# A change to a kernel

A Trainium2 kernel in Tile. Each change is traced through the code before it is run; then its result is given, and at the end why.

## The inputs

From the reference program:

~~~python
D_MODEL = 1024
BATCH = 1
SEQ = 256
DEPTH = 2
MEM_LEN = 256
D_FF = 2816
LN_EPS = 1e-5
RMS_EPS = 1e-6
ROPE_THETA = 10000.0
DEEPNORM_ALPHA = (2 * DEPTH) ** 0.25
DEEPNORM_BETA = (8 * DEPTH) ** -0.25
Q_BLOCK = 128
NEG_INF = -1e30
N_BRANCHES = 4
GMLP_CHUNK = 128
GMLP_GROUPS = 4
GMLP_WIDTH = 512
GMLP_GROUP_DIM = GMLP_WIDTH // GMLP_GROUPS
CONV_WIDTH = 512
CONV_K = 3
MLA_HEADS = 8
MLA_Q_RANK = 256
MLA_KV_RANK = 128
MLA_NOPE = 64
MLA_ROPE = 32
MLA_V = 64
NSA_HEADS = 8
NSA_KV_GROUPS = 2
NSA_HPG = NSA_HEADS // NSA_KV_GROUPS
NSA_DIM = 64
NSA_KV_WIDTH = NSA_KV_GROUPS * NSA_DIM
CMP_BLOCK = 32
CMP_STRIDE = 16
SLC_BLOCK = 64
SLC_TOPK = 8
WINDOW = 512
XATTN_HEADS = 4
XATTN_DIM = 128
IN_SPLITS = (GMLP_WIDTH, GMLP_WIDTH,
             CONV_WIDTH, CONV_WIDTH, CONV_WIDTH,
             MLA_Q_RANK, MLA_KV_RANK, MLA_ROPE,
             NSA_HEADS * NSA_DIM) + (NSA_KV_WIDTH,) * 6 + (NSA_HEADS * 3,) + (D_MODEL,) * N_BRANCHES
IN_WIDTH = sum(IN_SPLITS)
~~~

The reference program's inputs, by name, type and shape:

~~~text
x: float32 [1, 256, 1024]
mem: float32 [1, 256, 1024]
ffn1_w1: float32 [2, 1024, 2816]
ffn1_w3: float32 [2, 1024, 2816]
ffn1_w2: float32 [2, 2816, 1024]
ln1_g: float32 [2, 1024]
ln1_b: float32 [2, 1024]
w_in: float32 [2, 1024, 8376]
b_in: float32 [2, 8376]
gmlp_ln_g: float32 [2, 512]
gmlp_ln_b: float32 [2, 512]
gmlp_ws: float32 [2, 4, 128, 128]
gmlp_bs: float32 [2, 4, 128]
gmlp_wout: float32 [2, 512, 1024]
conv_w: float32 [2, 3, 512]
conv_wout: float32 [2, 512, 1024]
mla_qnorm_g: float32 [2, 256]
mla_kvnorm_g: float32 [2, 128]
mla_wuq: float32 [2, 256, 768]
mla_wukv: float32 [2, 128, 1024]
mla_wout: float32 [2, 512, 1024]
nsa_pe_k: float32 [2, 32, 64]
nsa_pe_v: float32 [2, 32, 64]
nsa_wcmp_k: float32 [2, 32, 64, 64]
nsa_wcmp_v: float32 [2, 32, 64, 64]
nsa_wout: float32 [2, 512, 1024]
w_o: float32 [2, 1024, 1024]
ln2_g: float32 [2, 1024]
ln2_b: float32 [2, 1024]
xattn_wq: float32 [2, 1024, 512]
xattn_wk: float32 [2, 1024, 512]
xattn_wv: float32 [2, 1024, 512]
xattn_wo: float32 [2, 512, 1024]
ln3_g: float32 [2, 1024]
ln3_b: float32 [2, 1024]
ffn2_w1: float32 [2, 1024, 2816]
ffn2_w3: float32 [2, 1024, 2816]
ffn2_w2: float32 [2, 2816, 1024]
ln4_g: float32 [2, 1024]
ln4_b: float32 [2, 1024]
~~~

## The kernel

This version passes the check below. Parts that the changes do not touch are left out, as marked.

~~~python
import math
from contextlib import ExitStack
import numpy as np
import concourse.bass as bass
import concourse.tile as tile
from concourse import mybir
F32 = mybir.dt.float32
F32R = mybir.dt.float32r
I32 = mybir.dt.int32
AF = mybir.ActivationFunctionType
ALU = mybir.AluOpType
AX = mybir.AxisListType
PSUM = bass.MemoryType.PSUM
P = 128
D = 1024
SEQ = 256
MEM = 256
DEPTH = 2
FF = 2816
LN_EPS = 1e-5
RMS_EPS = 1e-6
ALPHA = (2 * DEPTH) ** 0.25
NEG = -1e30
NT = SEQ // P
KD = D // P
HEADS = 8
NCMP = 15
SPLITS = [("u", 512), ("v", 512), ("cb", 512), ("cc", 512), ("ch", 512), ("qlat", 256), ("kvlat", 128),
          ("krope", 32), ("nq", 512), ("nkc", 128), ("nvc", 128), ("nks", 128), ("nvs", 128), ("nkw", 128),
          ("nvw", 128), ("ngate", 24), ("ga", 1024), ("gb", 1024), ("gc", 1024), ("gd", 1024)]
OFF = {}
_o = 0
for _n, _w in SPLITS:
    OFF[_n] = (_o, _o + _w)
    _o += _w
IN_WIDTH = _o
def _in_columns():
    r = lambda n: np.arange(*OFF[n])
    nq = r("nq").reshape(2, 4, 64).transpose(1, 0, 2).reshape(-1)
    gate = r("ngate").reshape(2, 4, 3)
    gate = np.concatenate([gate[:, :, 0].T.reshape(-1), gate[:, :, 1].reshape(-1), gate[:, :, 2].reshape(-1)])
    groups = [("za", [nq]), ("zb", [r("nks"), r("nkw"), r("nkc"), r("nvc")]),
              ("zc", [r("qlat"), r("kvlat"), r("krope")]), ("zd", [r("nvs"), r("nvw"), gate]),
              ("v", [r("v")]), ("u", [r("u")]), ("cc", [r("cc")]), ("ch", [r("ch")]), ("cb", [r("cb")]),
              ("ga", [r("ga")]), ("gb", [r("gb")]), ("gc", [r("gc")]), ("gd", [r("gd")])]
    cols, where, o = [], {}, 0
    for n, parts in groups:
        c = np.concatenate(parts)
        where[n] = (o, len(c))
        cols.append(c)
        o += len(c)
    return np.concatenate(cols), where
IN_COLS, ZW = _in_columns()
TURNED = ("u", "cc", "ch", "cb")
BCOLS = np.concatenate([np.arange(ZW[n][0], ZW[n][0] + 512) for n in TURNED])
WOUT_ROWS = np.arange(512).reshape(2, 4, 64).transpose(1, 0, 2).reshape(-1)
def _rope(pos, dim):
    inv = np.float32(10000.0) ** (-(np.arange(0, dim, 2, dtype=np.float32) / np.float32(dim)))
    ang = pos.astype(np.float32)[:, None] * inv[None, :].astype(np.float32)
    c, s = np.cos(ang), np.sin(ang)
    return np.concatenate([c, c], -1), np.concatenate([-s, s], -1)
def _constants():
    parts, where, o = [], {}, 0
    def put(name, a):
        nonlocal o
        a = np.asarray(a, np.float32)
        full = np.zeros((P, int(np.prod(a.shape[1:]))), np.float32)
        full[: a.shape[0]] = a.reshape(a.shape[0], -1)
        where[name] = (o, full.shape[1])
        parts.append(full)
        o += full.shape[1]
    i = np.arange(P)
    put("ident", np.eye(P))
    put("mhalf", np.full((P, 1), -0.5))
    put("cmask", np.where(i[None, :] <= i[:, None], 0.0, NEG))
    put("tri", i[:, None] <= i[None, :])
    pos = np.arange(SEQ)
    for nm, dim in (("rm", 32), ("rn", 64)):
        c, s = _rope(pos, dim)
        put(nm + "c", c.reshape(NT, P, dim).transpose(1, 0, 2))
        put(nm + "s", s.reshape(NT, P, dim).transpose(1, 0, 2))
    end = np.arange(NCMP) * 16 + 31
    valid = (end[None, :] <= pos[:, None]).reshape(NT, P, NCMP).transpose(1, 0, 2)
    put("cmpmask", np.where(valid, 0.0, NEG))
    put("cmpvalid", valid)
    sel = np.zeros((94, 4, 2, NCMP))
    for g in range(2):
        for n in range(NCMP):
            sel[64 + g * NCMP + n, :, g, n] = 1.0
    put("sel", sel)
    blk = np.zeros((4, 2, NCMP, 4, 2))
    for j in range(4):
        for g in range(2):
            blk[j, g, :, j, g] = 1.0
    put("blk", blk.reshape(120, 8))
    bd = np.zeros((2, 64, 2, NCMP))
    bd[0, :, 0] = 1.0
    bd[1, :, 1] = 1.0
    put("bd", bd.reshape(P, 30))
    c, s = _rope(np.tile(end, 2), 64)
    put("rcc", c)
    put("rcs", s)
    return np.concatenate(parts, 1), where
CONSTS, CW = _constants()
WEIGHTS = ["ffn1_w1", "ffn1_w3", "ffn1_w2", "w_in", "gmlp_wout", "conv_wout", "mla_wuq", "mla_wukv", "mla_wout",
           "nsa_wout", "w_o", "xattn_wq", "xattn_wk", "xattn_wv", "xattn_wo", "ffn2_w1", "ffn2_w3", "ffn2_w2"]
WSHAPE = {"ffn1_w1": (D, FF), "ffn1_w3": (D, FF), "ffn1_w2": (FF, D), "w_in": (D, IN_WIDTH),
          "gmlp_wout": (512, D), "conv_wout": (512, D), "mla_wuq": (256, 768), "mla_wukv": (128, 1024),
          "mla_wout": (512, D), "nsa_wout": (512, D), "w_o": (D, D), "xattn_wq": (D, 512), "xattn_wk": (D, 512),
          "xattn_wv": (D, 512), "xattn_wo": (512, D), "ffn2_w1": (D, FF), "ffn2_w3": (D, FF), "ffn2_w2": (FF, D)}
WTOTAL = DEPTH * sum(a * b for a, b in WSHAPE.values())
ROWS = {"ln1_g": D, "ln1_b": D, "ln2_g": D, "ln2_b": D, "ln3_g": D, "ln3_b": D, "ln4_g": D, "ln4_b": D,
        "b_in": IN_WIDTH, "gmlp_ln_g": 512, "gmlp_ln_b": 512, "gmlp_bs": 512, "mla_qnorm_g": 256, "mla_kvnorm_g": 128}
ROW_OFF = {}
# ... lines 115 to 118 left out
ROW_TOTAL = _o
SMALL = {"ws": 512, "bcol": 16, "cw": 12, "pek": 16, "pev": 16, "wck": 1024, "wcv": 1024}
SM_OFF = {}
# ... lines 122 to 125 left out
SM_TOTAL = _o
BRANCHES = (("a", "gmlp_wout"), ("b", "conv_wout"), ("d", "nsa_wout"), ("c", "mla_wout"))
RAW_BUFS = 4
RING_BUFS = 8
SA_BUFS = 24
SF_BUFS = 17
ORDERS = ["lunNcM12".replace("Nc", "cN"), "nlucNM12", "nclu1NM2", "nlc1uNM2", "lnuc1N2M", "nlc1NuM2", "l1uncNM2", "lnc1uMN2"]
ORDER = 5
POOLB = "bd"
MPRI = 600
X1PRI = 800
WPRI = 400
DEFER = 3
WARM = 10
class Build:
    def __init__(self, ctx, tc, aps):
# ... lines 142 to 144 left out
        pool = lambda n, **k: ctx.enter_context(tc.tile_pool(name=n, bufs=1, **k))
        self.p = pool("p")
        self.ps = pool("ps", space=PSUM)
# ... lines 148 to 150 left out
        self.cst = self.p.tile([P, CONSTS.shape[1] - P], F32, name="cst")
        self.ident = self.p.tile([P, P], F32, name="ident")
        self.xh = self.p.tile([P, NT, KD, P], F32R, name="xh")
        self.xl = self.p.tile([P, NT, KD, P], F32R, name="xl")
    def nm(self, s):
        self.uid += 1
        return f"{s}_{self.uid}"
    def c(self, name, rows=P):
        o, w = CW[name]
        o -= P
        return self.cst[:rows, o:o + w]
    def s(self, name, cols=512, dt=F32):
        t = self.p.tile([P, 512], dt, name=self.nm(name), tag="s" + self.stream,
                        bufs=SA_BUFS if self.stream == "a" else SF_BUFS)
        return t[:, :cols] if cols != 512 else t
    def tiny(self, name, cols=1, dt=F32):
        t = self.p.tile([P, 16], dt, name=self.nm(name), tag="tiny" + self.stream, bufs=24 if self.stream == "a" else 16)
        return t[:, :cols]
    def par(self, name, cols):
        return self.p.tile([P, cols], F32, name=self.nm(name), tag="par_" + name, bufs=1)
    def acc(self):
        return self.ps.tile([P, 512], F32, name=self.nm("acc"), tag="acc", bufs=3)
    def oacc(self):
        return self.ps.tile([P, 512], F32, name=self.nm("oacc"), tag="oacc", bufs=1)
    def tr(self):
        if self.stream == "f":
            return self.acc()
        return self.ps.tile([P, 512], F32, name=self.nm("tr"), tag="tr", bufs=2)
    def att(self):
        return self.ps.tile([P, 512], F32, name=self.nm("att"), tag="att", bufs=2)
    def row(self, name, l, o, w, dst):
        base = l * ROW_TOTAL + ROW_OFF[name] + o
        self.nc.sync.dma_start(dst, self.a["rows"][0:1, base:base + w].to_broadcast([P, w]))
    def small(self, name, l, dst, c0=0, w=None):
        w = w or SMALL[name]
        o = l * SM_TOTAL + SM_OFF[name] + c0
        self.nc.sync.dma_start(dst, self.a["small"][:, o:o + w])
    def unit(self, W, l, k0, nk, c0, w):
        nc = self.nc
        self.plan.append((W, l, k0, nk, c0, w))
        n = nk * w
        with self.tc.high_priority(offset=WPRI):
            src = self.a["wflat"][self.woff:self.woff + P * n].rearrange("(p f) -> p f", p=P)
            self.woff += P * n
            kp = max(1, 1024 // w)
            steps = [(k, min(kp, nk - k)) for k in range(0, nk, kp)]
            if self.woff == P * n:
                steps = [(0, 1), (1, 1)] + steps[1:]
            pieces = {}
            for k, kn in steps:
                m = kn * w
                raw = self.p.tile([P, 1024], F32, name=self.nm("raw"), tag="raw", bufs=RAW_BUFS)
                nc.sync.dma_start(raw[:, :m], src[:, k * w:k * w + m])
                hi = self.p.tile([P, 1024], F32R, name=self.nm("wh"), tag="wh", bufs=RING_BUFS)
                lo = self.p.tile([P, 1024], F32R, name=self.nm("wl"), tag="wl", bufs=RING_BUFS)
                nc.scalar.copy(hi[:, :m], raw[:, :m])
                nc.vector.tensor_sub(lo[:, :m], raw[:, :m], hi[:, :m])
                for i in range(kn):
                    pieces[k + i] = hi, lo, i
        def get(k, n0, n1):
            hi, lo, r = pieces[k]
            return hi[:, r * w + n0:r * w + n1], lo[:, r * w + n0:r * w + n1]
        return nk, get
    def mm3(self, out, ah, al, bh, bl, start, stop):
        mm = self.nc.tensor.matmul
        mm(out, ah, bh, start=start, stop=False, skip_group_check=True)
        mm(out, ah, bl, start=False, stop=False, skip_group_check=True)
        mm(out, al, bh, start=False, stop=stop, skip_group_check=True)
    def cols(self, W, l, c0, w, kt):
        nk = min(kt, max(1, 2048 // w))
        if w == 416 or w == 280:
            nk = 4
        ks = list(range(0, kt, nk))
        return [self.unit(W, l, k, e - k, c0, w) for k, e in zip(ks, ks[1:] + [kt])]
    def group(self, out, src, units, n0, n1):
        kt = sum(u[0] for u in units)
        i = 0
        for nk, get in units:
            for k in range(nk):
                ah, al = src(i)
                bh, bl = get(k, n0, n1)
                self.mm3(out, ah, al, bh, bl, i == 0, i == kt - 1)
                i += 1
                if i == DEFER:
                    self.flush()
    def flush(self, all=False):
        while self.later:
            self.later.pop(0)()
            if not all:
                break
    def split(self, ps, hi, lo, scale=1.0):
        nc = self.nc
        if scale == 1.0:
            nc.scalar.copy(hi, ps)
            nc.vector.tensor_sub(lo, ps, hi)
        else:
            nc.scalar.activation(hi, ps, AF.Copy, scale=scale)
            nc.vector.scalar_tensor_tensor(lo, ps, scale, hi, op0=ALU.mult, op1=ALU.subtract)
    def pair(self, name, src):
        h, lo = self.s(name + "h", dt=F32R), self.s(name + "l", dt=F32R)
        self.split(src, h, lo)
        return h, lo
    def transposes(self, srcs, rows=P, part=P):
        t = self.tr()
        for i, s in enumerate(srcs):
            self.nc.tensor.transpose(t[:rows, i * part:(i + 1) * part], s, self.ident[:part, :part])
        return t
    def big(self, t):
        return self.xh[:, t], self.xl[:, t]
    def both(self, k):
        return self.xh[:, :, k, :], self.xl[:, :, k, :]
    def to_xT(self, t, x, scale=1.0):
        h, lo = self.big(t)
        for q in range(2):
            ps = self.transposes([x[:, (4 * q + i) * P:(4 * q + i + 1) * P] for i in range(4)])
            pv = ps.rearrange("p (k t) -> p k t", k=4)
            self.split(pv, h[:, 4 * q:4 * q + 4, :], lo[:, 4 * q:4 * q + 4, :], scale)
        return lambda k: (h[:, k, :], lo[:, k, :])
    def rstd(self, var, scale, eps):
        nc = self.nc
        y, v = self.tiny("rstd"), self.tiny("var")
        nc.vector.tensor_scalar(v, var, scale, eps, op0=ALU.mult, op1=ALU.add)
        nc.gpsimd.tensor_tensor(y, v, self.c("mhalf"), op=ALU.pow)
        return y
    def stats(self, x, n):
        nc = self.nc
        h = n // 512
        st = self.p.tile([P, 2, 6], F32, name=self.nm("st"), tag="st", bufs=4)
        for i in range(h):
            nc.vector.bn_stats(st[:, i, :], x[:, i * 512:(i + 1) * 512])
        mv = self.tiny("mv", 2)
        nc.vector.bn_aggr(mv, st[:, :h, :])
        return mv
    def ln_params(self, which, l):
        nc = self.nc
        g = self.p.tile([P, D], F32, name=self.nm("lng"), tag="lng", bufs=1)
        b = self.p.tile([P, D], F32, name=self.nm("lnb"), tag="lnb", bufs=1)
        self.row(f"ln{which}_g", l, 0, D, g)
        self.row(f"ln{which}_b", l, 0, D, b)
        return g, b
    def layer_norm(self, t, accs, g, b, last=False):
        with self.tc.high_priority():
            return self._layer_norm(t, accs, g, b, last)
    def _layer_norm(self, t, accs, g, b, last):
        nc = self.nc
        x = self.x[t]
        st = self.p.tile([P, 2, 6], F32, name=self.nm("st"), tag="st", bufs=4)
# ... lines 298 to 360 left out
                def back(h=h, hh=hh, hl=hl, w=w):
                    ps = self.transposes([h[:, i * P:(i + 1) * P] for i in range(w // P)])
                    self.split(ps[:, :w], hh, hl)
                self.later.append(back)
        g, b = self.ln_params(lnw, l)
        def src(t, k):
            return tuple(z[:, (k % 4) * P:(k % 4 + 1) * P] for z in hT[t, k // 4])
        out = self.wide(w2, l, FF // P, src, (1,) * 8 + (3,))
        self.xT = [self.layer_norm(t, out[t], g, b, last) for t in range(NT)]
    def z(self, l, names, evac):
# ... lines 371 to 377 left out
        for t in range(NT):
            for n, w, u, bias in us:
                a = self.acc()
                self.group(a[:, :w], self.xT[t], u, 0, w)
                evac(n, t, a[:, :w], bias)
    def turned(self, W, l, c0, evac, src, units=None):
        us = units or self.cols(W, l, c0, 512, KD)
        for b in range(2):
            a = self.acc()
            for f in range(2):
                i = 0
                for nk, get in us:
                    for k in range(nk):
                        o = (2 * b + f) * P
                        self.mm3(a[:, f * SEQ:(f + 1) * SEQ], *get(k, o, o + P), *src(i), i == 0, i == KD - 1)
                        i += 1
                        if i == DEFER:
                            self.flush()
            evac(b, a)
    def rope(self, out, x, cos, sin, heads, half, rows=P):
        nc = self.nc
        n = heads * 2 * half
        t1, t2 = self.s("r1", n)[:rows], self.s("r2", n)[:rows]
        v1 = t1.rearrange("p (h d) -> p h d", h=heads)
        v2 = t2.rearrange("p (h d) -> p h d", h=heads)
        bc = lambda a: a[:, None, :].to_broadcast([rows, heads, a.shape[1]])
        nc.vector.tensor_mul(v1, x, bc(cos))
        nc.vector.tensor_mul(v2[:, :, :half], x[:, :, half:], bc(sin[:, :half]))
        nc.vector.tensor_mul(v2[:, :, half:], x[:, :, :half], bc(sin[:, half:]))
        nc.vector.tensor_add(out, v1, v2)
    def softmax(self, ps, heads, keys, scale, mask_at, gate=None):
        nc = self.nc
        n = heads * keys
        v = ps[:, :n].rearrange("p (h k) -> p h k", h=heads)
        if mask_at is not None:
            m = self.c("cmask")[:, None, :].to_broadcast([P, heads, P])
            nc.vector.tensor_add(v[:, :, mask_at:mask_at + P], v[:, :, mask_at:mask_at + P], m)
        mx = self.tiny("mx", heads)
        nc.vector.reduce_max(mx, v, axis=AX.X)
        nm = self.tiny("nm", heads)
        nc.vector.tensor_scalar(nm, mx, -scale, None, op0=ALU.mult)
        e = self.s("e", n)
        sm = self.tiny("sm", heads)
        for h in range(heads):
            nc.scalar.activation(e[:, h * keys:(h + 1) * keys], ps[:, h * keys:(h + 1) * keys], AF.Exp,
                                 bias=nm[:, h:h + 1], scale=scale, accum_out=sm[:, h:h + 1])
        r = self.tiny("r", heads)
        nc.vector.reciprocal(r, sm)
        if gate is not None:
            r2 = self.tiny("rg", heads)
            nc.vector.tensor_mul(r2, r, gate)
            r = r2
        ev = e.rearrange("p (h k) -> p h k", h=heads)
        nc.vector.tensor_mul(ev, ev, r[:, :, None].to_broadcast([P, heads, keys]))
        return e
    def attention(self, t, qT, kT, vT, scale, start, last, place, side, gate=None):
        nc = self.nc
        nk = (t + 1) * P
        per = 512 // nk
        banks = [0, 4] if t == 0 else [0, 4, 2, 6]
        for b in range(0, len(banks), 2):
            pair = banks[b:b + 2]
            pss = [self.att() for _ in pair]
            for i in range(per):
                for s in range(t + 1):
                    for h0, ps in zip(pair, pss):
                        nc.tensor.matmul(ps[:, i * nk + s * P:i * nk + (s + 1) * P], qT(h0 + i), kT(h0 + i, s),
                                         start=True, stop=True, skip_group_check=True)
            pTs = []
            for h0, ps in zip(pair, pss):
                e = self.softmax(ps, per, nk, scale, t * P, None if gate is None else gate[:, h0:h0 + per])
                pt = self.transposes([e[:, i * P:(i + 1) * P] for i in range(4)])
                pTs.append(self.s("pT"))
                nc.scalar.copy(pTs[-1], pt)
            jobs = [(h0 + i, s, pT[:, (i * (t + 1) + s) * P:(i * (t + 1) + s + 1) * P])
                    for h0, pT in zip(pair, pTs) for s in range(t + 1) for i in range(per)]
            sides = [[j for j in jobs if side(j[0]) == x] for x in range(2)]
            for h, s, p in (j for two in zip(*sides) for j in two):
                nc.tensor.matmul(place(h), vT(h, s), p, start=s == 0 and start(h), stop=last and s == t,
                                 skip_group_check=True)
    def nsa_prepare(self, S):
        nc = self.nc
        qT, kT, gate = {}, {}, {}
        for t in range(NT):
            q = S["za", t]
            qv = q.rearrange("p (h d) -> p h d", h=8)
            self.rope(qv, qv, self.c("rnc").rearrange("p (t d) -> p t d", t=NT)[:, t],
                      self.c("rns").rearrange("p (t d) -> p t d", t=NT)[:, t], 8, 32)
            k = S["zb", t]
            kv = k[:, :256].rearrange("p (h d) -> p h d", h=4)
            self.rope(kv, kv, self.c("rnc").rearrange("p (t d) -> p t d", t=NT)[:, t],
                      self.c("rns").rearrange("p (t d) -> p t d", t=NT)[:, t], 4, 32)
            ps = self.transposes([q[:, j * P:(j + 1) * P] for j in range(4)])
            qT[t] = self.s("qT")
            nc.scalar.copy(qT[t], ps)
            ps = self.transposes([k[:, j * P:(j + 1) * P] for j in range(2)])
            kT[t] = self.s("kT", 256)
            nc.scalar.copy(kT[t], ps[:, :256])
            gt = self.p.tile([P, 24], F32, name=self.nm("gate"), tag="gate", bufs=2)
            nc.scalar.activation(gt, S["zd", t][:, 256:280], AF.Tanh, scale=0.5)
            nc.vector.tensor_scalar(gt, gt, 0.5, 0.5, op0=ALU.mult, op1=ALU.add)
            gate[t] = gt
        return qT, kT, gate
    def nsa_attention(self, S, qT, kT, gate, kc, vrep):
        nc = self.nc
        scale = 64 ** -0.5
        o = {}
        for t in range(NT):
            ob = self.oacc()
            qv = qT[t].rearrange("p (j t) -> p j t", j=4)
            obv = ob.rearrange("p (j t) -> p j t", j=4)
            hq = lambda h: qv[(h // 4) * 64:(h // 4) * 64 + 64, h % 4, :]
            place = lambda h: obv[(h // 4) * 64:(h // 4) * 64 + 64, h % 4, :]
            for br in range(2):
                hk = lambda h, s: kT[s][(h // 4) * 64:(h // 4) * 64 + 64, br * P:(br + 1) * P]
                hv = lambda h, s: S["zd", s][:, br * P + (h // 4) * 64:br * P + (h // 4) * 64 + 64]
                self.attention(t, hq, hk, hv, scale, lambda h: br == 0 and h % 4 == 0, False, place,
                               lambda h: h // 4, gate[t][:, 8 + 8 * br:16 + 8 * br])
            ps = self.att()
            for j in range(4):
                nc.tensor.matmul(ps[:, j * 30:(j + 1) * 30], qv[:, j, :], kc, start=True, stop=True,
                                 skip_group_check=True)
            v = ps[:, :120].rearrange("p (h n) -> p h n", h=8)
            cm = self.c("cmpmask").rearrange("p (t n) -> p t n", t=NT)[:, t][:, None, :].to_broadcast([P, 8, NCMP])
            cv = self.c("cmpvalid").rearrange("p (t n) -> p t n", t=NT)[:, t][:, None, :].to_broadcast([P, 8, NCMP])
            e = self.s("ec", 120)
            ev = e.rearrange("p (h n) -> p h n", h=8)
            nc.vector.tensor_add(ev, v, cm)
            mx = self.tiny("mx", 8)
            nc.vector.reduce_max(mx, ev, axis=AX.X)
            nc.vector.tensor_sub(ev, ev, mx[:, :, None].to_broadcast([P, 8, NCMP]))
            nc.scalar.activation(e, e, AF.Exp, scale=scale)
            sm = self.tiny("sm", 8)
# ... lines 511 to 525 left out
    def compress(self, S):
        nc = self.nc
        parts = []
        for i, (nmw, nmp) in enumerate((("wck", "pek"), ("wcv", "pev"))):
            pe = S[nmp]
            kc = self.s("kc2")
            kv = kc.rearrange("p (g t) -> p g t", g=2)
            ps = self.tr()
            pv = ps.rearrange("p (g t) -> p g t", g=2)
            for t in range(NT):
                for g in range(2):
                    src = S["zb", t][:, 256 + i * P + g * 64:256 + i * P + (g + 1) * 64]
                    for par in range(2):
                        nc.tensor.matmul(pv[par * 64:(par + 1) * 64, g, t * P:(t + 1) * P], src, self.ident,
                                         start=True, stop=True, skip_group_check=True)
            nc.scalar.copy(kv[:64], pv[:64])
            nc.scalar.copy(kv[64:, :, :SEQ - 1], pv[64:, :, 1:])
            kcp = self.s("kcp", 480)
            kpv = kcp.rearrange("p (l g n) -> p l g n", l=16, g=2)
            for g in range(2):
                b = kv[:, g, :]
                src = bass.AP(tensor=b.tensor, offset=b.offset, ap=[b.ap[0], [2, 16], [16, NCMP]])
                nc.vector.tensor_add(kpv[:, :, g, :], src, pe[:, :, None].to_broadcast([P, 16, NCMP]))
            parts.append((kcp, S[nmw]))
        po = self.att()
        for k in range(16):
            for i, (kcp, w) in enumerate(parts):
                nc.tensor.matmul(po[64 * i:64 * i + 30, :64], kcp[:, k * 30:(k + 1) * 30],
                                 w[k // 8][:, k % 8 * 64:(k % 8 + 1) * 64], start=k == 0, stop=k == 15,
                                 skip_group_check=True)
        c = self.s("cmp", P)
        kr = self.s("kraw", 64)[:30]
        nc.scalar.copy(kr, po[:30, :64])
        nc.scalar.copy(c[64:94, :64], po[64:94, :64])
        cv = c[:30].rearrange("p (u d) -> p u d", u=2)
        self.rope(cv[:, 0:1, :], kr[:, None, :], self.c("rcc", 30), self.c("rcs", 30), 1, 32, rows=30)
        nc.vector.tensor_copy(cv[:, 1, :], cv[:, 0, :])
        pt = self.tr()
        nc.tensor.transpose(pt[:, :30], c[:30], self.ident[:30, :30])
        kcT = self.s("kcT", 30)
        nc.vector.tensor_mul(kcT, pt[:, :30], self.c("bd"))
        pr = self.tr()
        nc.tensor.matmul(pr[:120, :64], self.c("sel", 94)[64:], c[64:94, :64], start=True, stop=True,
                         skip_group_check=True)
        vr = self.s("vrep")[:120]
        nc.vector.tensor_mul(vr.rearrange("p (h d) -> p h d", h=8),
                             pr[:120, None, :64].to_broadcast([120, 8, 64]),
                             self.c("blk", 120)[:, :, None].to_broadcast([120, 8, 64]))
        return kcT, vr
    def mla_latents(self, S):
        nc = self.nc
        qg = S["qg"]
        latT = {}
        kpe = {}
        for t in range(NT):
            z = S["zc", t]
            sq = self.s("sq", 384)
            ss = self.tiny("ss", 2)
            for i, (a, b) in enumerate(((0, 256), (256, 384))):
                nc.scalar.activation(sq[:, a:b], z[:, a:b], AF.Square, accum_out=ss[:, i:i + 1])
                r = self.rstd(ss[:, i:i + 1], 1.0 / (b - a), RMS_EPS)
                nc.vector.scalar_tensor_tensor(z[:, a:b], z[:, a:b], r, qg[:, a:b], op0=ALU.mult, op1=ALU.mult)
            ps = self.transposes([z[:, i * P:(i + 1) * P] for i in range(3)])
            h, lo = self.s("lh", 384, F32R), self.s("ll", 384, F32R)
            self.split(ps[:, :384], h, lo)
            latT[t] = (h, lo)
            kp = self.s("kpe", 32)
            self.rope(kp[:, None, :], z[:, None, 384:416], self.c("rmc").rearrange("p (t d) -> p t d", t=NT)[:, t],
                      self.c("rms").rearrange("p (t d) -> p t d", t=NT)[:, t], 1, 16)
            kpe[t] = kp
        return latT, kpe
    def mla_up(self, l, latT, kpe):
        nc = self.nc
        uq = self.unit("mla_wuq", l, 0, 2, 0, 768)
        ukv = self.unit("mla_wukv", l, 0, 1, 0, 1024)
        qT, kT, V = {}, {}, {}
        for t in range(NT):
            h, lo = latT[t]
            cos = self.c("rmc").rearrange("p (t d) -> p t d", t=NT)[:, t]
            sin = self.c("rms").rearrange("p (t d) -> p t d", t=NT)[:, t]
            V[t] = self.s("mv")
            for half in range(2):
                a = self.att()
                self.group(a[:, :384], lambda k: (h[:, k * P:(k + 1) * P], lo[:, k * P:(k + 1) * P]), [uq],
                           half * 384, half * 384 + 384)
                q = self.s("mq", 384)
                nc.scalar.copy(q, a[:, :384])
                qv = q.rearrange("p (h d) -> p h d", h=4)
                self.rope(qv[:, :, 64:], qv[:, :, 64:], cos, sin, 4, 16)
                ps = self.transposes([qv[:, i, :] for i in range(4)], rows=96)
                qT[t, half] = self.s("mqT")[:96]
                nc.scalar.copy(qT[t, half], ps[:96])
                a = self.att()
                self.group(a, lambda k: (h[:, 256:], lo[:, 256:]), [ukv], half * 512, half * 512 + 512)
                av = a.rearrange("p (h d) -> p h d", h=4)
                k = self.s("mk", 384)
                kv = k.rearrange("p (h d) -> p h d", h=4)
                nc.scalar.copy(kv[:, :, :64], av[:, :, :64])
                nc.vector.tensor_copy(V[t].rearrange("p (h d) -> p h d", h=8)[:, half * 4:half * 4 + 4, :],
                                      av[:, :, 64:])
                nc.vector.tensor_copy(kv[:, :, 64:], kpe[t][:, None, :].to_broadcast([P, 4, 32]))
                ps = self.transposes([kv[:, i, :] for i in range(4)], rows=96)
                kT[t, half] = self.s("mkT")[:96]
                nc.scalar.copy(kT[t, half], ps[:96])
        return qT, kT, V
    def mla_attention(self, qT, kT, V):
        nc = self.nc
        o = {}
        for t in range(NT):
            ob = self.oacc()
            obv = ob.rearrange("p (j t) -> p j t", j=4)
            sl = lambda h: slice((h % 4) * P, (h % 4 + 1) * P)
            self.attention(t, lambda h: qT[t, h // 4][:, sl(h)], lambda h, s: kT[s, h // 4][:, sl(h)],
                           lambda h, s: V[s][:, h * 64:(h + 1) * 64], 96 ** -0.5, lambda h: h < 2, True,
                           lambda h: obv[(h % 2) * 64:(h % 2) * 64 + 64, h // 2, :], lambda h: h % 2)
            o[t] = self.pair("oC", ob)
        return o
    def gmlp(self, l, S):
        nc = self.nc
        g, b, ws, bs = S["gg"], S["gb"], S["ws"], S["bs"]
        wv = ws.rearrange("p (g t) -> p g t", g=4)
        nc.vector.tensor_mul(wv, wv, self.c("tri")[:, None, :].to_broadcast([P, 4, P]))
        out = {}
        for t in range(NT):
            v = S["v", t]
            mv = self.stats(v, 512)
            r = self.rstd(mv[:, 1:2], 1.0, LN_EPS)
            nc.vector.scalar_tensor_tensor(v, v, mv[:, 0:1], g, op0=ALU.subtract, op1=ALU.mult)
            nc.vector.scalar_tensor_tensor(v, v, r, b, op0=ALU.mult, op1=ALU.add)
        sp = {}
        def spatial(j):
            ps = self.acc()
            for i in range(2):
                f = 2 * j + i
                for t in range(NT):
                    nc.tensor.matmul(ps[:, (i * NT + t) * P:(i * NT + t + 1) * P], S["v", t][:, f * P:(f + 1) * P],
                                     ws[:, f * P:(f + 1) * P], start=True, stop=True, skip_group_check=True)
            sp[j] = self.s("sp")
            r = bs[:, j * 2 * P:(j + 1) * 2 * P].rearrange("p (i q) -> p i q", i=2)
            nc.vector.tensor_add(sp[j].rearrange("p (i t q) -> p i t q", i=2, t=NT),
                                 ps.rearrange("p (i t q) -> p i t q", i=2, t=NT),
                                 r[:, :, None, :].to_broadcast([P, 2, NT, P]))
        def gated(j, a):
            for i in range(2):
                sl = slice(i * SEQ, (i + 1) * SEQ)
                nc.vector.scalar_tensor_tensor(sp[j][:, sl], a[:, sl], self.bias("u", 2 * j + i), sp[j][:, sl],
                                               op0=ALU.add, op1=ALU.mult)
            out[j] = self.pair("ya", sp[j])
        for j in range(2):
            spatial(j)
        self.turned("w_in", l, ZW["u"][0], gated, self.both)
        return out
    def bias(self, name, f):
        c = TURNED.index(name) * 4 + f
        return self.bcol[:, c:c + 1]
    def conv(self, l, S):
# ... lines 682 to 684 left out
        z = self.p.tile([P, 4, SEQ + 2], F32, name=self.nm("zpT"), tag="zpT", bufs=1)
        nc.vector.memset(z[:, :, 0:2], 0.0)
        def first(j, a):
            cc[j] = self.s("cc")
            for i in range(2):
                sl = slice(i * SEQ, (i + 1) * SEQ)
                nc.scalar.activation(cc[j][:, sl], a[:, sl], AF.Identity, bias=self.bias("cc", 2 * j + i))
        def second(j, a):
            y[j] = self.s("y")
            for i in range(2):
                f = 2 * j + i
                sl = slice(i * SEQ, (i + 1) * SEQ)
                nc.vector.scalar_tensor_tensor(z[:, f, 2:], a[:, sl], self.bias("ch", f), cc[j][:, sl],
                                               op0=ALU.add, op1=ALU.mult)
                nc.vector.tensor_scalar(y[j][:, sl], z[:, f, 0:SEQ], cwv[:, f, 0:1], None, op0=ALU.mult)
                for k in (1, 2):
                    nc.vector.scalar_tensor_tensor(y[j][:, sl], z[:, f, k:k + SEQ], cwv[:, f, k:k + 1], y[j][:, sl],
                                                   op0=ALU.mult, op1=ALU.add)
        def third(j, a):
            for i in range(2):
                sl = slice(i * SEQ, (i + 1) * SEQ)
                nc.vector.scalar_tensor_tensor(y[j][:, sl], a[:, sl], self.bias("cb", 2 * j + i), y[j][:, sl],
                                               op0=ALU.add, op1=ALU.mult)
            out[j] = self.pair("yb", y[j])
# ... lines 709 to 711 left out
    def mixing(self, l):
        nc = self.nc
        S = {}
        def keep(n, t, a, bias):
            S[n[0], t] = s = self.s("z" + n[0], a.shape[1])
            nc.vector.tensor_add(s, a, bias)
# ... lines 718 to 739 left out
        Y = {}
        R = {}
# ... lines 742 to 756 left out
        M = {}
        for br, W in BRANCHES:
            for halves in ((0,), (1,)) if br != BRANCHES[-1][0] else ((0, 1),):
                T = {}
                def gate(name, t, a, bias):
                    T[t, name[1]] = s = self.s("T")
                    nc.vector.tensor_add(s, a, bias)
                    nc.scalar.activation(s, s, AF.Tanh, scale=0.5)
# ... lines 765 to 768 left out
                        def src(k):
                            o = (k % 2 * NT + t) * P
                            return tuple(y[:, o:o + P] for y in Y[br][k // 2])
                    else:
                        def src(k):
                            return tuple(y[:, k * P:(k + 1) * P] for y in Y[br][t])
# ... lines 775 to 785 left out
        MT = []
# ... lines 787 to 798 left out
        return out, g, b
    def wide(self, W, l, kt, src, blocks):
        out = {t: [self.acc(), self.oacc() if t == 0 else self.acc()] for t in range(NT)}
        k = 0
# ... lines 803 to 819 left out
    def load_memT(self):
        nc = self.nc
        self.memT = []
        self.stream = "f"
        for q in range(KD // 2):
            r = self.s("memr")
            nc.sync.dma_start(r, self.a["memt"][:, q * 512:(q + 1) * 512])
            h, lo = self.s("memh", dt=F32R), self.s("meml", dt=F32R)
            self.split(r, h, lo)
            self.memT += [(h[:, i * MEM:(i + 1) * MEM], lo[:, i * MEM:(i + 1) * MEM]) for i in range(2)]
        self.stream = "a"
        self.KT = {}
    def xattn_k(self, l, pair):
        nc = self.nc
        nk, get = self.unit("xattn_wk", l, 0, KD, pair * 256, 256)
        a = self.att()
        for hh in range(2):
            for k in range(nk):
                self.mm3(a[:, hh * MEM:(hh + 1) * MEM], *get(k, hh * P, (hh + 1) * P), *self.memT[k], k == 0,
                         k == KD - 1)
        self.KT[pair] = self.s("KT")
        nc.scalar.copy(self.KT[pair], a)
    def xattn_v(self, l, s):
        nc = self.nc
        if s == 0:
            self.vu = self.cols("xattn_wv", l, 0, 512, KD)
            self.V = {}
        a = self.acc()
        self.group(a, lambda k: tuple(m[:, s * P:(s + 1) * P] for m in self.memT[k]), self.vu, 0, 512)
        self.V[s] = self.s("XV")
        nc.scalar.copy(self.V[s], a)
    def xattn(self, l):
        nc = self.nc
        scale = 128 ** -0.5
        qT = {}
        self.xattn_v(l, 0)
        def keep(b, a):
            qT[b] = self.s("xqT")
            nc.scalar.copy(qT[b], a)
        self.turned("xattn_wq", l, 0, keep, self.both)
        E = {}
        for t in range(NT):
            for pair in range(2):
                ps = self.att()
                for i in range(2):
                    h = pair * 2 + i
                    nc.tensor.matmul(ps[:, i * MEM:(i + 1) * MEM], qT[pair][:, i * SEQ + t * P:i * SEQ + (t + 1) * P],
                                     self.KT[pair][:, i * MEM:(i + 1) * MEM], start=True, stop=True,
                                     skip_group_check=True)
                E[t, pair] = self.softmax(ps, 2, MEM, scale, None)
        self.xattn_v(l, 1)
        out = {}
        for t in range(NT):
            ob = self.acc()
            for pair in range(2):
                e = E[t, pair]
                pt = self.transposes([e[:, i * P:(i + 1) * P] for i in range(4)])
                pT = self.s("xpT")
                nc.scalar.copy(pT, pt)
                for i in range(2):
                    h = pair * 2 + i
                    for s in range(2):
                        nc.tensor.matmul(ob[:, h * P:(h + 1) * P], self.V[s][:, h * P:(h + 1) * P],
                                         pT[:, (i * 2 + s) * P:(i * 2 + s + 1) * P], start=s == 0, stop=s == 1,
                                         skip_group_check=True)
            oT = self.pair("xo", ob)
            if t == 0:
                us = [self.unit("xattn_wo", l, k, 2, 0, D) for k in (0, 2)]
            out[t] = [self.acc(), self.oacc() if t == 0 else self.acc()]
            for n in range(2):
                for k in range(4):
                    self.mm3(out[t][n], oT[0][:, k * P:(k + 1) * P], oT[1][:, k * P:(k + 1) * P],
                             *us[k // 2][1](k % 2, n * 512, n * 512 + 512), k == 0, k == 3)
        return out
    def run(self):
        nc = self.nc
        self.x = [self.p.tile([P, D], F32, name=f"x{t}") for t in range(NT)]
        self.xT = []
        warm = self.p.tile([P, P], F32, name="warm")
        nc.vector.memset(warm, 0.0)
        a = self.acc()
        for i in range(WARM):
            nc.tensor.matmul(a[:, :P], warm, warm, start=True, stop=True, skip_group_check=True)
        for q in range(2):
            for t in range(NT):
                h, lo = self.big(t)
                r = self.s("xr")
                nc.sync.dma_start(r, self.a["xt"][:, t * D + q * 512:t * D + (q + 1) * 512])
                sl = slice(4 * q, 4 * q + 4)
                self.split(r.rearrange("p (k t) -> p k t", k=4), h[:, sl, :], lo[:, sl, :])
        self.xT = [lambda k, t=t: (self.xh[:, t, k, :], self.xl[:, t, k, :]) for t in range(NT)]
        nc.sync.dma_start(self.ident, self.a["consts"][:, :P])
        for t in range(NT):
            nc.sync.dma_start(self.x[t], self.a["x"][t * P:(t + 1) * P, :])
        nc.sync.dma_start(self.cst, self.a["consts"][:, P:])
        for l in range(DEPTH):
            self.ffn(l, 1, 1)
            out, g, b = self.mixing(l)
            self.xattn_k(l, 1)
            self.xT = [self.layer_norm(t, out[t], g, b) for t in range(NT)]
            g, b = self.ln_params(3, l)
            out = self.xattn(l)
            self.xT = [self.layer_norm(t, out[t], g, b) for t in range(NT)]
            self.ffn(l, 2, 4, last=l == DEPTH - 1)
        assert self.woff == WTOTAL, (self.woff, WTOTAL)
def _layout(inputs, plan):
    f = lambda n: np.asarray(inputs[n], np.float32)
    W = {n: f(n) for n in WEIGHTS}
    W["w_in"] = W["w_in"][:, :, IN_COLS]
    W["nsa_wout"] = W["nsa_wout"][:, WOUT_ROWS, :]
    def cut(n, l, k0, nk, c0, w):
        if isinstance(n, tuple):
            return np.concatenate([cut(m, l, k0, nk, c0, w // len(n)) for m in n], 1)
        return W[n][l, k0 * P:(k0 + nk) * P, c0:c0 + w]
    flat = np.concatenate([
        cut(n, l, k0, nk, c0, w).reshape(nk, P, w).transpose(1, 0, 2).reshape(-1) for n, l, k0, nk, c0, w in plan])
    rows, small = [], []
    b_in = f("b_in")[:, IN_COLS]
    for l in range(DEPTH):
        for n in ROWS:
            rows.append(b_in[l] if n == "b_in" else f(n)[l].reshape(-1))
        small += [
            f("gmlp_ws")[l].transpose(2, 0, 1).reshape(P, 512),
            b_in[l][BCOLS].reshape(16, P).T,
            f("conv_w")[l].reshape(3, 4, P).transpose(2, 1, 0).reshape(P, 12),
            f("nsa_pe_k")[l].reshape(16, 2, 64).transpose(1, 2, 0).reshape(P, 16),
            f("nsa_pe_v")[l].reshape(16, 2, 64).transpose(1, 2, 0).reshape(P, 16),
            f("nsa_wcmp_k")[l].reshape(16, 2, 64, 64).transpose(1, 2, 0, 3).reshape(P, 1024),
            f("nsa_wcmp_v")[l].reshape(16, 2, 64, 64).transpose(1, 2, 0, 3).reshape(P, 1024),
        ]
    return {"wflat": flat, "rows": np.concatenate(rows)[None, :], "small": np.concatenate(small, 1),
            "consts": CONSTS, "x": f("x")[0],
            "xt": f("x")[0].reshape(NT, P, KD, P).transpose(3, 0, 2, 1).reshape(P, -1),
            "memt": f("mem")[0].reshape(MEM, KD, P).transpose(2, 1, 0).reshape(P, -1)}
_SHAPES = {"wflat": (WTOTAL,), "rows": (1, DEPTH * ROW_TOTAL), "small": (P, DEPTH * SM_TOTAL),
           "consts": CONSTS.shape, "x": (SEQ, D), "xt": (P, NT * D), "memt": (P, KD * MEM)}
def _program():
    import concourse.bacc as bacc
    nc = bacc.Bacc("TRN2", target_bir_lowering=False, num_devices=1)
    aps = {n: nc.dram_tensor(f"in_{n}_dram", s, F32, kind="ExternalInput").ap() for n, s in _SHAPES.items()}
    aps["out"] = nc.dram_tensor("out_0_dram", (SEQ, D), F32, kind="ExternalOutput").ap()
    with tile.TileContext(nc) as tc:
        with ExitStack() as ctx:
            b = Build(ctx, tc, aps)
            b.run()
    return nc, b.plan
def kernel(**inputs):
    from concourse.bass_utils import run_bass_kernel_spmd
    nc, plan = _program()
    arrays = {f"in_{n}_dram": np.ascontiguousarray(a) for n, a in _layout(inputs, plan).items()}
    r = run_bass_kernel_spmd(nc, [arrays], core_ids=[0])
    return r.results[0]["out_0_dram"].reshape(1, SEQ, D)
~~~

## The check

Each version is built for the chip and then run in the instruction-level simulator with its race detector on. The run must end, and the outputs must be finite and agree with the reference within bounds. A version can fail by a data race, a semaphore race, a deadlock, NaN or inf, wrong values, a read of memory that it has not written, or a refusal by the build. The simulator fills memory that was never written with NaN and refuses most reads of bytes that still belong to an earlier tile. Tile gives a tile its slot at its first write; tiles of one tag take their slots in the order in which the code first writes them, while other ready work may be reordered; a deadlock over slots is found when the kernel is built. The race detector takes semaphore waits and drains, with what follows from them, as order. Queue order serves between TensorE's matmuls and transposes, except in the row-tile case below; on another engine it does not order a compute instruction's write after an earlier compute instruction's read, whatever the distance. It also counts as data races, when nothing orders them, two engines on one PSUM bank and 32-partition quadrant, reads included; two matmuls from different row tiles of one tiling mode into one bank and quadrant; and two Pool instructions in which different Q7 cores both read or both write the same 16 partitions, the cores being counted from each operand's start partition. A wait on an engine's compute instruction covers its earlier compute instructions. Most reads of SBUF or PSUM bytes last written under another tensor's name are refused, padding included.

## Change 1, to the kernel above

~~~diff
--- before.py
+++ after.py
@@ -54,6 +54,10 @@
 TURNED = ("u", "cc", "ch", "cb")
 BCOLS = np.concatenate([np.arange(ZW[n][0], ZW[n][0] + 512) for n in TURNED])
 WOUT_ROWS = np.arange(512).reshape(2, 4, 64).transpose(1, 0, 2).reshape(-1)
+_h = np.arange(768).reshape(8, 96)
+UQ_COLS = np.concatenate([_h[:, :64].reshape(-1), _h[:, 64:].reshape(-1)])
+_h = np.arange(1024).reshape(8, 128)
+UKV_COLS = np.concatenate([_h[:, :64].reshape(-1), _h[:, 64:].reshape(-1)])
 def _rope(pos, dim):
     inv = np.float32(10000.0) ** (-(np.arange(0, dim, 2, dtype=np.float32) / np.float32(dim)))
     ang = pos.astype(np.float32)[:, None] * inv[None, :].astype(np.float32)
@@ -440,9 +444,13 @@
             pss = [self.att() for _ in pair]
             for i in range(per):
                 for s in range(t + 1):
-                    for h0, ps in zip(pair, pss):
-                        nc.tensor.matmul(ps[:, i * nk + s * P:i * nk + (s + 1) * P], qT(h0 + i), kT(h0 + i, s),
-                                         start=True, stop=True, skip_group_check=True)
+                    two = isinstance(qT(0), tuple)
+                    both = [(ps, h0 + (i ^ (two and h0 == pair[1])), h0) for h0, ps in zip(pair, pss)]
+                    for j in range(2 if two else 1):
+                        for ps, h, h0 in both:
+                            o = (h - h0) * nk + s * P
+                            a, b = (qT(h)[j], kT(h, s)[j]) if two else (qT(h), kT(h, s))
+                            nc.tensor.matmul(ps[:, o:o + P], a, b, start=j == 0, stop=j == two, skip_group_check=True)
             pTs = []
             for h0, ps in zip(pair, pss):
                 e = self.softmax(ps, per, nk, scale, t * P, None if gate is None else gate[:, h0:h0 + per])
@@ -586,56 +594,69 @@
                 r = self.rstd(ss[:, i:i + 1], 1.0 / (b - a), RMS_EPS)
                 nc.vector.scalar_tensor_tensor(z[:, a:b], z[:, a:b], r, qg[:, a:b], op0=ALU.mult, op1=ALU.mult)
             ps = self.transposes([z[:, i * P:(i + 1) * P] for i in range(3)])
-            h, lo = self.s("lh", 384, F32R), self.s("ll", 384, F32R)
-            self.split(ps[:, :384], h, lo)
-            latT[t] = (h, lo)
-            kp = self.s("kpe", 32)
-            self.rope(kp[:, None, :], z[:, None, 384:416], self.c("rmc").rearrange("p (t d) -> p t d", t=NT)[:, t],
+            if t == 0:
+                lat = [(self.s("qh", dt=F32R), self.s("ql", dt=F32R)), (self.s("kh", 256, F32R), self.s("kl", 256, F32R))]
+                lat = [tuple(y.rearrange("p (k q) -> p k q", q=SEQ) for y in x) for x in lat]
+            pv = ps[:, :384].rearrange("p (k t) -> p k t", k=3)
+            for (h, lo), sl in zip(lat, (slice(0, 2), slice(2, 3))):
+                self.split(pv[:, sl, :], h[:, :, t * P:(t + 1) * P], lo[:, :, t * P:(t + 1) * P])
+            kp = self.s("kpe", P)
+            kv = kp.rearrange("p (i d) -> p i d", i=4)
+            self.rope(kv[:, 0:1, :], z[:, None, 384:416], self.c("rmc").rearrange("p (t d) -> p t d", t=NT)[:, t],
                       self.c("rms").rearrange("p (t d) -> p t d", t=NT)[:, t], 1, 16)
+            nc.vector.tensor_copy(kv[:, 1:4, :], kv[:, 0:1, :].to_broadcast([P, 3, 32]))
             kpe[t] = kp
-        return latT, kpe
-    def mla_up(self, l, latT, kpe):
-        nc = self.nc
-        uq = self.unit("mla_wuq", l, 0, 2, 0, 768)
-        ukv = self.unit("mla_wukv", l, 0, 1, 0, 1024)
-        qT, kT, V = {}, {}, {}
-        for t in range(NT):
-            h, lo = latT[t]
-            cos = self.c("rmc").rearrange("p (t d) -> p t d", t=NT)[:, t]
-            sin = self.c("rms").rearrange("p (t d) -> p t d", t=NT)[:, t]
+        return lat, kpe
+    def mla_up(self, l, lat, kpe):
+        nc = self.nc
+        uq = self.unit("mla_wuq", l, 0, 2, 0, 768)[1]
+        ukv = self.unit("mla_wukv", l, 0, 1, 0, 1024)[1]
+        q, k = lat
+        qn, kn, qp, V = {}, {}, {}, {}
+        kt = self.s("kpT", SEQ)
+        for t in range(NT):
+            ps = self.transposes([kpe[t]])
+            nc.scalar.copy(kt[:, t * P:(t + 1) * P], ps[:, :P])
+        def nope(out, w, x, nk):
+            for b in range(2):
+                a = self.att()
+                for f in range(2):
+                    for i in range(nk):
+                        o = (2 * b + f) * P
+                        self.mm3(a[:, f * SEQ:(f + 1) * SEQ], *w(i, o, o + P), x[0][:, i, :], x[1][:, i, :], i == 0,
+                                 i == nk - 1)
+                out[b] = self.s("nope")
+                nc.scalar.copy(out[b], a)
+        nope(kn, ukv, k, 1)
+        nope(qn, uq, q, 2)
+        for t in range(NT):
+            tok = slice(t * P, (t + 1) * P)
+            a = self.att()
+            for i in range(2):
+                self.mm3(a[:, :256], q[0][:, i, tok], q[1][:, i, tok], *uq(i, 512, 768), i == 0, i == 1)
+            y = self.s("qp", 256)
+            self.rope(y.rearrange("p (h d) -> p h d", h=8), a[:, :256].rearrange("p (h d) -> p h d", h=8),
+                      self.c("rmc").rearrange("p (t d) -> p t d", t=NT)[:, t],
+                      self.c("rms").rearrange("p (t d) -> p t d", t=NT)[:, t], 8, 16)
+            ps = self.transposes([y[:, g * P:(g + 1) * P] for g in range(2)])
+            qp[t] = self.s("qpT", 256)
+            nc.scalar.copy(qp[t], ps[:, :256])
+            a = self.att()
+            self.mm3(a, k[0][:, 0, tok], k[1][:, 0, tok], *ukv(0, 512, 1024), True, True)
             V[t] = self.s("mv")
-            for half in range(2):
-                a = self.att()
-                self.group(a[:, :384], lambda k: (h[:, k * P:(k + 1) * P], lo[:, k * P:(k + 1) * P]), [uq],
-                           half * 384, half * 384 + 384)
-                q = self.s("mq", 384)
-                nc.scalar.copy(q, a[:, :384])
-                qv = q.rearrange("p (h d) -> p h d", h=4)
-                self.rope(qv[:, :, 64:], qv[:, :, 64:], cos, sin, 4, 16)
-                ps = self.transposes([qv[:, i, :] for i in range(4)], rows=96)
-                qT[t, half] = self.s("mqT")[:96]
-                nc.scalar.copy(qT[t, half], ps[:96])
-                a = self.att()
-                self.group(a, lambda k: (h[:, 256:], lo[:, 256:]), [ukv], half * 512, half * 512 + 512)
-                av = a.rearrange("p (h d) -> p h d", h=4)
-                k = self.s("mk", 384)
-                kv = k.rearrange("p (h d) -> p h d", h=4)
-                nc.scalar.copy(kv[:, :, :64], av[:, :, :64])
-                nc.vector.tensor_copy(V[t].rearrange("p (h d) -> p h d", h=8)[:, half * 4:half * 4 + 4, :],
-                                      av[:, :, 64:])
-                nc.vector.tensor_copy(kv[:, :, 64:], kpe[t][:, None, :].to_broadcast([P, 4, 32]))
-                ps = self.transposes([kv[:, i, :] for i in range(4)], rows=96)
-                kT[t, half] = self.s("mkT")[:96]
-                nc.scalar.copy(kT[t, half], ps[:96])
-        return qT, kT, V
+            nc.scalar.copy(V[t], a)
+        return (qn, qp), (kn, kt), V
     def mla_attention(self, qT, kT, V):
         nc = self.nc
         o = {}
         for t in range(NT):
             ob = self.oacc()
             obv = ob.rearrange("p (j t) -> p j t", j=4)
-            sl = lambda h: slice((h % 4) * P, (h % 4 + 1) * P)
-            self.attention(t, lambda h: qT[t, h // 4][:, sl(h)], lambda h, s: kT[s, h // 4][:, sl(h)],
+            (qn, qp), (kn, kt) = qT, kT
+            half = lambda x, h, i: x[h // 4][h % 2 * 64:h % 2 * 64 + 64, h % 4 // 2 * SEQ + i * P:h % 4 // 2 * SEQ + i * P + P]
+            part = lambda x, h, c: x[h % 4 * 32:h % 4 * 32 + 32, c * P:(c + 1) * P]
+            self.attention(t, lambda h: (half(qn, h, t), part(qp[t], h, h // 4)),
+                           lambda h, s: (half(kn, h, s), part(kt, h, s)),
                            lambda h, s: V[s][:, h * 64:(h + 1) * 64], 96 ** -0.5, lambda h: h < 2, True,
                            lambda h: obv[(h % 2) * 64:(h % 2) * 64 + 64, h // 2, :], lambda h: h % 2)
             o[t] = self.pair("oC", ob)
@@ -927,6 +948,7 @@
     W = {n: f(n) for n in WEIGHTS}
     W["w_in"] = W["w_in"][:, :, IN_COLS]
     W["nsa_wout"] = W["nsa_wout"][:, WOUT_ROWS, :]
+    W["mla_wuq"], W["mla_wukv"] = W["mla_wuq"][:, :, UQ_COLS], W["mla_wukv"][:, :, UKV_COLS]
     def cut(n, l, k0, nk, c0, w):
         if isinstance(n, tuple):
             return np.concatenate([cut(m, l, k0, nk, c0, w // len(n)) for m in n], 1)
~~~

### Trace

1. Hunks in order.
- UQ_COLS, UKV_COLS: host column orders, all nope columns first, then rope (q) or v (kv) columns.
- `attention` score loop: for tuple operands, two accumulating matmuls (j = 0, 1) per score block in the `att` PSUM tiles (bufs 2, one bank each).
- `mla_latents`: four F32R `sa` tiles (qh, ql, kh, kl) for both token tiles; `kpe` becomes [128, 128], the 32 rope columns four times.
- `mla_up`: `kpT`, `nope` tiles, `qp`, `qpT`, `mv`, all tag `sa`; PSUM tags `att`, `tr`.
- `mla_attention`: operand slicers `half` (64 partitions) and `part` (32 partitions).
- `_layout`: permutes `mla_wuq` and `mla_wukv`.

2. Do the weight columns match their readers? UQ_COLS puts head h nope at h·64 and head h rope at 512 + h·32. `uq(i, 512, 768)`: w = 768 gives kp = 1, one piece per k, columns 512:768 of 768 written. `ukv(0, 512, 1024)` is v of head h at h·64, which `V[s][:, h * 64:(h + 1) * 64]` reads. The `unit` calls keep their order and sizes, so `woff` is unchanged.

3. Are the latent tiles written before they are read? qh is [P, 2, 256], kh is [P, 1, 256]. `self.split(pv[:, sl, :], h[:, :, t * P:(t + 1) * P], ...)` fills columns 0:128 at t = 0 and 128:256 at t = 1; `pv` chunks 0:2 go to q, chunk 2 to kv. Both trips end before `mla_up` reads. `kp` columns 0:32 come from `rope`, 32:128 from the copy, whose source and destination are disjoint. All 128 columns that the transpose reads are written.

4. Does `half` find the right head? In `nope`, block 2b+f holds heads 4b+2f (partitions 0:64) and 4b+2f+1 (64:128), at columns f·256. For h = 0: tile 0, rows 0:64, column 0. For h = 3: tile 0, rows 64:128, column 256. For h = 7: tile 1, rows 64:128, column 256 + i·128. All agree. Each f group opens with `start` and finishes before the next one clears the bits.

5. Does `part` agree? `qp[t]` column block g holds heads 4g..4g+3 at partitions (h%4)·32; `part(qp[t], h, h // 4)` reads that. `kt` holds four copies, and both operands start on the same partition: 0, 32, 64 or 96. The Trainium skill, "TensorE: Matmul & The Clock Gate", lists 0/32/64/96 as the row positions, taken from the operands' start partition. It also has a remark that quadrant 3 is unsupported in an `xbus_sel` table; that table is about column groups, and every score output here spans 128 columns. The start at 96 remains a smaller build risk, since the printed lines do not show the builder's own check.

6. Index arithmetic of the score loop. `i ^ (two and h0 == pair[1])` is i ^ 0 for the first tile and i ^ 1 for the second. For NSA `two` is False, so h = h0 + i, `start` and `stop` are both True, as before. For MLA at t = 0: nk = 128, per = 4, pair = [0, 4], tiles A and B, columns o = (h − h0)·128. Row tile in brackets:
- i = 0: j0 A h0 (64 rows at 0), B h5 (64 at 64); j1 A h0 (32 at 0), B h5 (32 at 32).
- i = 1: j0 A h1 (64 at 64), B h4 (64 at 0); j1 A h1 (32 at 32), B h4 (32 at 0).
- i = 2: j0 A h2 (64 at 0), B h7 (64 at 64); j1 A h2 (32 at 64), B h7 (32 at 96).
- i = 3: j0 A h3 (64 at 64), B h6 (64 at 0); j1 A h3 (32 at 96), B h6 (32 at 64).
Every column block of A and B is covered once. At t = 1, per = 2, pairs [0, 4] and [2, 6], o runs 0, 128, 256, 384 for A; i ^ 1 stays within 0..1.

7. Is the accumulation sound? In each bank j0 (`start=True`) is followed by j1 of the same block before the next `start` in that bank. A start clears bits and keeps data, so finished blocks survive. The sum is nope·nope + rope·rope with scale 96^−0.5, the same value as before.

8. Do two row tiles of one tiling mode write one bank and quadrant? Bank A receives, in the 64-row mode, h0 from row tile 0 (i = 0), then h1 from row tile 64 (i = 1), then row tile 0, then 64. In the 32-row mode it receives row tiles 0, 32, 64, 96. Each output `ps[:, o:o + P]` covers all 128 partitions, so all four quadrants are shared. The Trainium skill, "PSUM — Partial Sum Buffer", states that different row tiles cannot access one bank at the same time, that software must synchronise them, and that disjoint columns of a bank still collide.

9. Did the earlier code have this pattern? For NSA, bank A takes heads 0..3, all on partitions 0:64, and bank B heads 4..7 on 64:128: one row tile per bank. Old MLA used `[:96]` at partition 0 for every head. So the mix of row tiles in a bank is new, brought in by `h % 2 * 64` and `h % 4 * 32`. The XOR only makes the two matmuls of one j, one in A and one in B, differ in both bank and row tile; across i it does not hold a bank to one row tile.

10. Does anything order A h0 j0 before A h1 j0? Between them stand three matmuls: B h5 j0, A h0 j1, B h5 j1. No other engine touches A or B until `softmax`, so no cross-engine wait for an access to A or B arises between the two. Tile gives two TensorE instructions on one tile queue order only, and the check does not accept queue order across row tiles. The operand waits point at ScalarE copies, not at score matmuls; h0 and h1 read the same tiles `qn[0]`, `kn[0]`, `qp[0]`, `kt`. A chain through a change of tiling mode (64, 32, 64) could count as order if the detector treats a mode switch that way; the Trainium skill does not say, and the check names only waits and drains besides queue order. On the stated rule the pair is unordered, and so are the j1 matmuls of h0 and h1 (rows 0 and 32).

11. Slots of tag `sa` (24). Live at the peak of the new path: 4 latent tiles, `kt`, 4 `nope`, 2 `qpT`, 2 `mv`, short-lived `qp`, r1, r2, about 16; the old path held 4 latent, 2 kpe, 8 qT/kT, 2 V, about the same. Other live tiles are set in `mixing`, whose lines are left out. No tag or buf count changes, so the space total stays put.

12. Other engines. `rope` now reads `a[:, :256]` from PSUM: each `tensor_mul` has one PSUM tensor input, and only VectorE reads that bank. `split` has ScalarE then VectorE on `tr`, ordered through `hi`; the second ScalarE copy after the first VectorE read is a same-bank pair of two engines within one tensor, which Tile serialises. The output matmuls into `ob` are untouched.

13. Weighing. Indices, values and first writes close. A refusal of the 32-row operand at partition 96 would come first but is only possible. The row-tile conflict of steps 8 to 10 follows from the printed loop on every schedule, first in layer 0, t = 0, at i = 1, unless a mode switch orders it. The forecast is a data race on the `att` bank.

Verdict before the run: it fails with a data race (chance of passing: 27 in 100).

### Result

The version failed with a data race.

~~~text
PsumBankConflict: PSUM bank conflict (core 0): PE WRITE(att_629_2717) and the earlier PE WRITE(att_629_2717) both use PSUM bank 7, partitions 0-31, and nothing orders them: the earlier instruction is PE instruction #1769 and engine PE is only synchronized with PE instructions through #1748. PSUM collision: two Tensor Engine matmuls from different row tiles (stationary operands at SBUF partitions 0 and 64, tiling mode 64x128) write the same PSUM bank quadrant (partitions 0-127 and 0-127) without ordering. The PE array runs different row tiles of one tiling mode concurrently; on trn2 this is NRT error 1004 (PSUM_COLLISION) at 4 or more fp32 columns per matmul and silently wrong sums at 1-2 columns.
Prior Instruction I-2719 :  PE Matmult wait:S[DVE_49]>=359 out=[dt.float32@att_629_2717_set:[[512, 128], [1, 128]]] in=[dt.float32@nope_605_2625_set:[[512, 64], [1, 128]], dt.float32@nope_609_2649_set:[[512, 64], [1, 128]]] start_tensor_calc=True stop_tensor_calc=False tile_size=(64, 128) tile_position=(0, 0) 
Current Instruction I-2723 :  PE Matmult out=[dt.float32@att_629_2717_set+128:[[512, 128], [1, 128]]] in=[dt.float32@nope_605_2625_set+32768:[[512, 64], [1, 128]], dt.float32@nope_609_2649_set+32768:[[512, 64], [1, 128]]] start_tensor_calc=True stop_tensor_calc=False tile_size=(64, 128) tile_position=(64, 0) 
~~~

## Trying a fix

Steps 8 to 10 found it. In `att_629_2717`, I-2719 is head 0's first nope matmul at row position 0, and I-2723 is head 1's at 64, columns from 128. PE is synchronised only through #1748, not #1769. Each bank needs one row tile, for rope too.

~~~diff
--- before.py
+++ after.py
@@ -56,7 +56,7 @@
 WOUT_ROWS = np.arange(512).reshape(2, 4, 64).transpose(1, 0, 2).reshape(-1)
 _h = np.arange(768).reshape(8, 96)
-UQ_COLS = np.concatenate([_h[:, :64].reshape(-1), _h[:, 64:].reshape(-1)])
+UQ_COLS = np.concatenate([_h[[0, 4, 1, 5, 2, 6, 3, 7], :64].reshape(-1), _h[[0, 1, 4, 5, 2, 3, 6, 7], 64:].reshape(-1)])
 _h = np.arange(1024).reshape(8, 128)
-UKV_COLS = np.concatenate([_h[:, :64].reshape(-1), _h[:, 64:].reshape(-1)])
+UKV_COLS = np.concatenate([_h[[0, 4, 1, 5, 2, 6, 3, 7], :64].reshape(-1), _h[:, 64:].reshape(-1)])
 def _rope(pos, dim):
     inv = np.float32(10000.0) ** (-(np.arange(0, dim, 2, dtype=np.float32) / np.float32(dim)))
@@ -446,5 +446,5 @@
                 for s in range(t + 1):
                     two = isinstance(qT(0), tuple)
-                    both = [(ps, h0 + (i ^ (two and h0 == pair[1])), h0) for h0, ps in zip(pair, pss)]
+                    both = [(ps, h0 + i, h0) for h0, ps in zip(pair, pss)]
                     for j in range(2 if two else 1):
                         for ps, h, h0 in both:
@@ -601,9 +601,11 @@
             for (h, lo), sl in zip(lat, (slice(0, 2), slice(2, 3))):
                 self.split(pv[:, sl, :], h[:, :, t * P:(t + 1) * P], lo[:, :, t * P:(t + 1) * P])
-            kp = self.s("kpe", P)
-            kv = kp.rearrange("p (i d) -> p i d", i=4)
+            kp = self.s("kpe", 2 * P)
+            nc.vector.memset(kp, 0.0)
+            kv = kp.rearrange("p (i d) -> p i d", i=8)
             self.rope(kv[:, 0:1, :], z[:, None, 384:416], self.c("rmc").rearrange("p (t d) -> p t d", t=NT)[:, t],
                       self.c("rms").rearrange("p (t d) -> p t d", t=NT)[:, t], 1, 16)
-            nc.vector.tensor_copy(kv[:, 1:4, :], kv[:, 0:1, :].to_broadcast([P, 3, 32]))
+            for i in (2, 5, 7):
+                nc.vector.tensor_copy(kv[:, i, :], kv[:, 0, :])
             kpe[t] = kp
         return lat, kpe
@@ -614,8 +616,9 @@
         q, k = lat
         qn, kn, qp, V = {}, {}, {}, {}
-        kt = self.s("kpT", SEQ)
-        for t in range(NT):
-            ps = self.transposes([kpe[t]])
-            nc.scalar.copy(kt[:, t * P:(t + 1) * P], ps[:, :P])
+        kt = self.s("kpT")
+        ktv = kt.rearrange("p (v q) -> p v q", v=2)
+        for t in range(NT):
+            ps = self.transposes([kpe[t][:, v * P:(v + 1) * P] for v in range(2)])
+            nc.scalar.copy(ktv[:, :, t * P:(t + 1) * P], ps[:, :256].rearrange("p (v q) -> p v q", v=2))
         def nope(out, w, x, nk):
             for b in range(2):
@@ -654,8 +657,8 @@
             obv = ob.rearrange("p (j t) -> p j t", j=4)
             (qn, qp), (kn, kt) = qT, kT
-            half = lambda x, h, i: x[h // 4][h % 2 * 64:h % 2 * 64 + 64, h % 4 // 2 * SEQ + i * P:h % 4 // 2 * SEQ + i * P + P]
-            part = lambda x, h, c: x[h % 4 * 32:h % 4 * 32 + 32, c * P:(c + 1) * P]
-            self.attention(t, lambda h: (half(qn, h, t), part(qp[t], h, h // 4)),
-                           lambda h, s: (half(kn, h, s), part(kt, h, s)),
+            half = lambda x, h, i: x[h % 4 // 2][h // 4 * 64:h // 4 * 64 + 64, h % 2 * SEQ + i * P:h % 2 * SEQ + i * P + P]
+            part = lambda x, h, c: x[h // 4 * 64:h // 4 * 64 + 64, c * P:(c + 1) * P]
+            self.attention(t, lambda h: (half(qn, h, t), part(qp[t], h, h % 4 // 2)),
+                           lambda h, s: (half(kn, h, s), part(kt, h, h % 2 * NT + s)),
                            lambda h, s: V[s][:, h * 64:(h + 1) * 64], 96 ** -0.5, lambda h: h < 2, True,
                            lambda h: obv[(h % 2) * 64:(h % 2) * 64 + 64, h // 2, :], lambda h: h % 2)
~~~

Heads 0 to 3 now use only partitions 0:64, heads 4 to 7 only 64:128, so each score bank sees one row tile, as in NSA. Zeros in `kt` remove the other head from the 64-row rope product. `kpT` and `kpe` keep one slot each. The risks are a slip in the head permutations, or a fault in the new latent and projection code that the race hid; both look small, and no count grows. Chance of passing: 86 in 100.

The patched version passed the check.

The run confirms that no check fires once each MLA score bank keeps to one row tile; the patched version was not run on a chip. The patch cures the fault and adds no wait. It gives up the 32-row rope products for 64-row ones, half zeros. "Each bank needs one row tile": order between row tiles would also do. "no count grows": slots do not, but memsets, copies and transposes do.

## Why change 1 failed

The rule is in the message and in the Trainium skill, "PSUM — Partial Sum Buffer": different row tiles of one tiling mode must not write one bank and quadrant without synchronisation, even at disjoint columns. Before the change, NSA's `h // 4` rows and MLA's `[:96]` held each score bank to one row tile. Whether a chip is harmed here is open: by that page, such matmuls left unordered give error 1004 at 4 or more columns, and these write a whole block, but the change of tiling mode between them may order them there (not run).

The trace in hindsight. Steps 8 to 10 decided it and hold; the message's ids leave room for the three matmuls that step 10 puts between the pair. Step 10's doubt is settled for the check: the 32-row matmuls in between do not count as order. Step 5's doubt is settled for the build, which accepted the operand at partition 96; nothing is shown for the chip. The second conflict, between the 32-row matmuls from rows 0, 32, 64 and 96, was not reached; the patched version lacks it, since `part` starts at `h // 4 * 64`. Step 11 rested on left-out lines of `mixing` and on an estimate; both versions were built without a deadlock over slots.

To carry over. When a change slices matmul operands to fewer than 128 partitions, list for each PSUM tile the start partitions of all matmuls that write it. Two row tiles of one tiling mode in one bank and quadrant need order from a wait or a drain; alternating banks in queue order does not give it.
